# A change to a kernel

A Trainium2 kernel in Tile. Each change is traced through the code before it is run; then its result is given, and at the end why.

## The inputs

From the reference program:

~~~python
D_MODEL = 1024
BATCH = 1
SEQ = 1024
DEPTH = 2
F32 = jnp.float32
GDN_HEADS = 6
GDN_DK = 64
GDN_DV = 64
GDN_CONV = 5
GDN_CHUNK = 64
GDN_QK_W = GDN_HEADS * GDN_DK
GDN_W = GDN_HEADS * GDN_DV
GDN_QKV_W = 2 * GDN_QK_W + GDN_W
MLA_HEADS = 6
MLA_NOPE = 64
MLA_ROPE = 32
MLA_V = 64
MLA_Q_RANK = 192
MLA_KV_RANK = 128
MLA_QBLOCK = 128
ROPE_THETA = 10000.0
MLA_W = MLA_HEADS * MLA_V
RWKV_HEADS = 4
RWKV_HD = 64
RWKV_DECAY_LORA = 64
RWKV_ICLR_LORA = 64
RWKV_W = RWKV_HEADS * RWKV_HD
RWKV_SHIFT_W = 3 * RWKV_W + RWKV_DECAY_LORA + RWKV_ICLR_LORA
RWKV_LN_EPS = 64e-5
D_MIX = GDN_W + MLA_W + RWKV_W
NORM_EPS = 1e-6
N_IN = sum(width for _, width in IN_LAYOUT)
DEPTH_2 = 1
N_META = 16
D_CONV = D_MODEL
CONV_WIDTH = 31
HG_HEADS = 8
HG_DK = 128
HG_DV = D_MODEL // HG_HEADS
D_HK = HG_HEADS * HG_DK
D_HV = HG_HEADS * HG_DV
CHUNK = 64
EPS = 1e-6
SPLIT_SIZES = (D_CONV, D_CONV, D_CONV, D_HK, D_HK, D_HV, D_HV, D_MODEL, D_MODEL)
_first_inputs = second_inputs
def setup_inputs(seed=0):
    out = dict(first_inputs(seed))
    for name, value in second_inputs(seed + 1).items():
        if name != "x":
            out[name + "_2"] = value
    return out
def setup_inputs(seed=0):
    import zlib
    import numpy as np
    out = dict(_drawn_inputs(seed))
    spreads = {}
    factors = {'gdn_norm_g': 3.007,
     'mla_q_norm_g': 8.0,
     'mla_kv_norm_g': 8.0,
     'rwkv_k_k': 3.812,
     'rwkv_k_a': 3.398,
     'rwkv_ln_g': 4.195,
     'rwkv_ln_b': 3.82}
    for name, (base, spread) in spreads.items():
        noise = np.random.default_rng([zlib.crc32(name.encode()), seed]).standard_normal(out[name].shape)
        drawn = base * np.exp(spread * noise) if base else spread * noise
        out[name] = jnp.asarray(drawn.astype(out[name].dtype))
    for name, factor in factors.items():
        out[name] = (out[name] * factor).astype(out[name].dtype)
    return out
~~~

## The kernel

This version passes the check below. Parts that the changes do not touch are left out, as marked.

~~~python
import math
from contextlib import ExitStack
import numpy as np
import concourse.bacc as bacc
import concourse.bass as bass
import concourse.tile as tile
from concourse import mybir
from concourse._compat import with_exitstack
from concourse.bass_utils import run_bass_kernel_spmd
F32 = mybir.dt.float32
F32R = mybir.dt.float32r
I32 = mybir.dt.int32
# ... lines 13 to 15 left out
PSUM = bass.MemoryType.PSUM
DRAM = bass.MemoryType.DRAM
T = 1024
NST = 16
CH = 64
HALVES = [slice(0, 512), slice(512, 1024)]
def constants():
    cols, at = [], {}
# ... lines 24 to 27 left out
        at[name] = (sum(c.shape[1] for c in cols), a.shape[1])
# ... lines 29 to 31 left out
    gt = (i64[:, None] > i64[None, :]).astype(np.float32)
# ... lines 33 to 40 left out
    lt = gt.T
# ... lines 42 to 71 left out
class K:
# ... lines 73 to 75 left out
    def pool(self, name, bufs=1, **kw):
        return self.ctx.enter_context(self.tc.tile_pool(name=name, bufs=bufs, **kw))
    def c(self, name):
        a, n = CAT[name]
        return self.cst[:, a : a + n]
    def psum(self, ex, **banks):
        return [
            ex.enter_context(self.tc.tile_pool(name=self.name(nm), bufs=b, space=PSUM, reuse_waits="tile"))
            for nm, b in banks.items()
        ]
# ... lines 86 to 88 left out
def b3(ap, n):
    return ap.unsqueeze(2).broadcast_to([ap.shape[0], ap.shape[1], n])
def rsqrt_to(k, out, src, bias_eps, bias_ln="zero", scale=1.0):
    nc = k.nc
    nc.scalar.activation(out, src, AF.Ln, bias=k.c(bias_eps), scale=scale)
    nc.scalar.activation(out, out, AF.Exp, bias=k.c(bias_ln), scale=-0.5)
def gdn_prep(k, misc, prm, eg_dram):
# ... lines 96 to 119 left out
    ps = k.ps.tile([128, 512], F32, tag="mm", name=k.name("ps"))
# ... lines 121 to 127 left out
    gs = k.small.tile([128, 2, 96], F32, tag="gs", name=k.name("gs"))
    ex = k.small.tile([128, 3, 96], F32, tag="ex", name=k.name("ex"))
    pv = ps.rearrange("p (s f) -> p s f", f=32)
    for d in range(2):
        h = slice(d * 64, d * 64 + 64)
        for kind in range(2):
            o = 12 * kind + 6 * d
            src = pv[h, :, o : o + 6].rearrange("p s (h z) -> p h s z", z=2)
            if d:
                src = src[:, :, :, ::-1]
            nc.vector.tensor_copy(gs[h, kind, :].rearrange("p (h s z) -> p h s z", h=3, z=2), src)
    ps2 = k.ps.tile([128, 512], F32, tag="mm", name=k.name("ps"))
    for i, m in enumerate(("trif", "mseg", "bones")):
        nc.tensor.matmul(ps2[:, i * 96 : i * 96 + 96], lhsT=k.c(m), rhs=gs[:, 0, :], start=True, stop=True)
    nc.scalar.activation(ex.rearrange("p a b -> p (a b)"), ps2[:, :288], AF.Exp)
    return gs, ex
def conv5(k, eng, out, pad, w):
# ... lines 145 to 219 stand in the diff
                for z in range(2):
# ... lines 221 to 230 stand in the diff
        o = lan[p] if q < 2 else lan[p].rearrange("p r c -> p c r")
# ... lines 232 to 239 stand in the diff
        p = slice(q * 32, q * 32 + 32)
        i0 = (q % 2) * 32
        src = xl[p] if q < 2 else xl[p].rearrange("p r c -> p c r")
# ... lines 243 to 258 stand in the diff
        for j in range(16):
            nn = b * 16 + j
            c = slice(j * 32, j * 32 + 32)
            nc.tensor.matmul(ps[0:32, c], lhsT=w[32:64, nn, :], rhs=xt[32:64, nn, 32:64], start=True, stop=True)
            nc.tensor.matmul(ps[96:128, c], lhsT=w[64:96, nn, :], rhs=xt[64:96, nn, 0:32], start=True, stop=True, tile_position=(64, 96))
# ... lines 264 to 354 stand in the diff
    nc = k.nc
    nl = lan.shape[0]
    x = pool.tile([nl, 32, 32], F32, tag="xl", name=k.name("xl"))
    nc.gpsimd.memset(x, 0.0)
    nc.gpsimd.memset(x.rearrange("p r c -> p (r c)")[:, ::33], 1.0)
    eng.tensor_scalar(x[:, 1:, 0:1], lan[:, 1:, 0:1], -1.0, None, op0=ALU.mult)
    for j in range(1, 31):
        m = 31 - j
        eng.tensor_scalar(x[:, j + 1 :, j : j + 1], lan[:, j + 1 :, j : j + 1], -1.0, None, op0=ALU.mult)
        t = pool.tile([nl, 256], F32, tag="lt", name=k.name("lt"))[:, : m * j].rearrange("p (r c) -> p r c", c=j)
# ... lines 365 to 375 left out
def load_shifted(k, raw, prm, i, c0, tag, pool=None):
    nc, g = k.nc, k.g
    pad = g.tile([128, T + 2], F32, tag="t4", name=k.name("pad"))
# ... lines 379 to 384 left out
def rwkv_prep(k, raw_wdad, prm):
# ... lines 386 to 388 left out
    c0, hw0, ha0, hka, oka, hrk = pc[:, 0:7], pc[:, 7:11], pc[:, 11:15], pc[:, 15:17], pc[:, 17:19], None
# ... lines 390 to 398 left out
    for sl in HALVES:
        nc.scalar.activation(wa[0:64, sl], wa[0:64, sl], AF.Tanh)
    return dict(c0=c0, hw0=hw0, ha0=ha0, hka=hka, oka=oka, hrk=hr, wa=wa)
def rwkv_features(k, gi, raw, prm, P):
    nc, g = k.nc, k.g
    n = k.name
    gs = slice(gi, gi + 1)
# ... lines 406 to 409 left out
    for sl in HALVES:
        sq = g.tile([128, 512], F32, tag="sq", name=n("sq"))
        nc.scalar.activation(sq, k_[:, sl], AF.Square, scale=prm("k_k")[:, gs])
        ps = k.ps.tile([128, 512], F32, tag="mm", name=n("ps"))
        nc.tensor.matmul(ps, lhsT=k.c("bones"), rhs=sq, start=True, stop=True)
# ... lines 415 to 417 left out
    return dict(r=r_, k=k_, v=v_, kk=kk, kms=kms)
# ... lines 419 to 421 left out
    gs = slice(gi, gi + 1)
# ... lines 423 to 429 left out
    for sl in HALVES:
        ps = k.ps.tile([128, 512], F32, tag="mm", name=n("ps"))
        nc.tensor.matmul(ps, lhsT=w2a2[0:64, d, gi * 128 : gi * 128 + 128], rhs=P["wa"][0:64, sl], start=True, stop=True)
        nc.scalar.activation(lw[:, sl], ps, AF.Tanh, bias=P["hw0"][:, ix : ix + 1], scale=0.5)
        ps = k.ps.tile([128, 512], F32, tag="mm", name=n("ps"))
        nc.tensor.matmul(ps, lhsT=w2a2[64:128, d, gi * 128 : gi * 128 + 128], rhs=P["wa"][64:128, sl], start=True, stop=True)
# ... lines 436 to 442 left out
    cv = v3(cum)
# ... lines 444 to 447 left out
    for sl in HALVES:
# ... lines 449 to 473 left out
            ps = k.ps.tile([128, 512], F32, tag="mm", name=n("ps"))
# ... lines 475 to 481 left out
    lanx = g.tile([128, 32, 32], F32, tag="lan", name=n("lan"))
    lan = lanx[0:64]
# ... lines 484 to 489 left out
    xl = lane_inverse(k, nc.vector, g, lan)
# ... lines 491 to 495 left out
        ps = k.ps.tile([128, 512], F32, tag="mm", name=n("ps"))
        for j in range(4):
            nc.tensor.transpose(ps[:, j * 128 : j * 128 + 128], rkf[:, b * 4 + j], k.c("ident"))
        nc.scalar.activation(flat(vz[up, cs]), ps[up], AF.Copy)
        ps = k.ps.tile([128, 512], F32, tag="mm", name=n("ps"))
        for j in range(4):
            c = b * 4 + j
            nc.tensor.transpose(ps[0:64, j * 128 : j * 128 + 128], v_[:, c * 64 : c * 64 + 64], k.c("ident"))
        nc.scalar.activation(flat(vz[0:64, cs]), ps[0:64], AF.Copy)
        ps = k.ps.tile([128, 512], F32, tag="mm", name=n("ps"))
        for j in range(4):
            nc.tensor.transpose(ps[:, j * 128 : j * 128 + 128], kbf[:, b * 4 + j], k.c("ident"))
        nc.scalar.activation(flat(kbt[:, cs]), ps, AF.Copy)
    xt = ga
# ... lines 510 to 520 left out
        ns = slice(b * 16, b * 16 + 16)
        ps = k.ps.tile([128, 512], F32, tag="mm", name=n("ps"))
# ... lines 523 to 528 left out
        ps = k.ps.tile([128, 512], F32, tag="mm", name=n("ps"))
# ... lines 530 to 537 left out
        ps = k.ps.tile([128, 512], F32, tag="mm", name=n("ps"))
# ... lines 539 to 545 left out
            ps = k.ps.tile([128, 512], F32, tag="mm", name=n("ps"))
# ... lines 547 to 551 left out
            ps = k.ps.tile([128, 512], F32, tag="mm", name=n("ps"))
# ... lines 553 to 558 left out
        cc = slice((c % 8) * 64, (c % 8) * 64 + 64)
# ... lines 560 to 562 left out
                ps = k.ps.tile([128, 512], F32, tag="mm", name=n("psz"))
# ... lines 564 to 566 left out
            ps = k.ps.tile([128, 512], F32, tag="mm", name=n("psh"))
# ... lines 568 to 595 left out
    gs = slice(gi, gi + 1)
    bon, kms = F["v"], F["kms"]
    nc.vector.scalar_tensor_tensor(kms, kms, P["hrk"][:, gs], F["r"], op0=ALU.mult, op1=ALU.mult)
    for sl in HALVES:
        ps = k.ps.tile([128, 512], F32, tag="mm", name=n("ps"))
        nc.tensor.matmul(ps, lhsT=k.c("bones"), rhs=kms[:, sl], start=True, stop=True)
        nc.vector.tensor_tensor(bon[:, sl], ps, bon[:, sl], op=ALU.mult)
    for sl in HALVES:
        ps = k.ps.tile([128, 512], F32, tag="mm", name=n("ps"))
        nc.tensor.matmul(ps, lhsT=k.c("bones"), rhs=ys[:, sl], start=True, stop=True)
        nc.vector.scalar_tensor_tensor(ys[:, sl], ps, -1.0 / 64, ys[:, sl], op0=ALU.mult, op1=ALU.add)
        sq = g.tile([128, 512], F32, tag="sq", name=n("sq"))
        nc.scalar.activation(sq, ys[:, sl], AF.Square)
        ps = k.ps.tile([128, 512], F32, tag="mm", name=n("ps"))
        nc.tensor.matmul(ps, lhsT=k.c("bones"), rhs=sq, start=True, stop=True)
# ... lines 611 to 648 left out
def mla(k, raw, prm, wuq, wukv, cs_d, y_out):
    nc, g = k.nc, k.g
    n = k.name
    lo, hi = slice(0, 64), slice(64, 128)
# ... lines 653 to 662 left out
    for sl in HALVES:
# ... lines 664 to 666 left out
        split_hi_lo(k, kh[R, sl], kl[R, sl], kr[R], lo_eng="dve")
    for sl in HALVES:
        s0 = g.tile([128, 512], F32, tag="sq", name=n("sq"))
# ... lines 670 to 672 left out
        ps = k.mS.tile([128, 512], F32, tag="S", name=n("ps"))
        nc.tensor.matmul(ps, lhsT=k.c("ones"), rhs=s0, start=True, stop=False)
        nc.tensor.matmul(ps, lhsT=k.c("ones")[lo], rhs=s1[lo], start=False, stop=True)
# ... lines 676 to 678 left out
        s0 = g.tile([128, 512], F32, tag="sq", name=n("sq"))
        nc.scalar.activation(s0, ckv[:, sl], AF.Square)
        ps = k.mS.tile([128, 512], F32, tag="S", name=n("ps"))
        nc.tensor.matmul(ps, lhsT=k.c("ones"), rhs=s0, start=True, stop=True)
        rsqrt_to(k, s0, ps, "eps6", scale=1.0 / 128)
        nc.vector.scalar_tensor_tensor(ckv[:, sl], ckv[:, sl], prm("kvng"), s0, op0=ALU.mult, op1=ALU.mult)
    for hp in range(3):
# ... lines 686 to 694 left out
            ps = k.mT.tile([128, 512], F32, tag="T", name=n("ps"))
# ... lines 696 to 701 left out
        for z in range(2):
            zr = slice(z * 64, z * 64 + 64)
            for sl in HALVES:
                ps = k.mS.tile([128, 512], F32, tag="S", name=n("ps"))
# ... lines 706 to 712 left out
                ps = k.mS.tile([128, 512], F32, tag="S", name=n("ps"))
# ... lines 714 to 716 left out
            sums = g.tile([128, 8, 2], F32, tag="sums", name=n("sums"))
            for t in range(8):
                ts = slice(t * 128, t * 128 + 128)
                pss = [k.mS.tile([128, 512], F32, tag="S", name=n("pss")) for _ in range(2)]
# ... lines 721 to 730 left out
                if t % 4 == 0:
                    pso = k.mo.tile([128, 512], F32, tag="o", name=n("pso"))
                for b in range(2):
                    ps = k.mT.tile([128, 512], F32, tag="T", name=n("ps"))
                    pt = g.tile([128, 512], F32, tag="pt", name=n("pt"))
                    for j in range(4):
                        kt = b * 4 + j
                        nc.tensor.transpose(ps[:, j * 128 : j * 128 + 128], p[:, kt * 128 : kt * 128 + 128], k.c("ident"))
# ... lines 739 to 753 left out
        for b, sl in enumerate(HALVES):
            ps = k.mT.tile([128, 512], F32, tag="T", name=n("ps"))
            for j in range(4):
                nc.tensor.transpose(ps[:, j * 128 : j * 128 + 128], rr[:, b * 4 + j].rearrange("p h e -> p (h e)"), k.c("ident"))
            nc.vector.tensor_tensor(y[:, sl], y[:, sl], ps, op=ALU.mult)
        nc.sync.dma_start(y_out[hp], y)
def split_hi_lo(k, hi, lo, src, hi_eng="act", lo_eng="pool"):
    nc = k.nc
    if hi_eng == "act":
        nc.scalar.activation(hi, src, AF.Copy)
    else:
        nc.vector.tensor_copy(hi, src)
    e = nc.gpsimd if lo_eng == "pool" else nc.vector
    e.tensor_tensor(lo, src, hi.bitcast(F32), op=ALU.subtract)
# ... lines 768 to 791 stand in the diff
def rstd_rows(k, pool, x, ntile=8):
    nc = k.nc
    n = k.name
    ps = k.ps.tile([128, 512], F32, tag="mm", name=n("ps"))
    for i in range(8):
        sq = pool.tile([128, T], F32, tag="nsq", name=n("nsq"))
        nc.scalar.activation(sq, x[i], AF.Square)
# ... lines 799 to 802 left out
    r = pool.tile([128, 8], F32, tag="rstd", name=n("rstd"))
    e = pool.tile([128, 8], F32, tag="rexp", name=n("rexp"))
# ... lines 805 to 808 left out
def spread_rows(k, pool, r, hf):
    nc = k.nc
    n = k.name
    ps = k.ps.tile([128, 512], F32, tag="mm", name=n("ps"))
    for j in range(4):
        dg = pool.tile([128, 128], F32, tag="dg", name=n("dg"))
        nc.vector.tensor_scalar(dg, k.c("ident"), r[:, hf * 4 + j : hf * 4 + j + 1], None, op0=ALU.mult)
# ... lines 816 to 820 left out
    for hf, sl in enumerate(HALVES):
        ps = spread_rows(k, pool, r, hf)
        for i in range(8):
            t = pool.tile([128, 512], F32, tag="nt", name=k.name("nt"))
# ... lines 825 to 835 left out
def hgrn_head(k, h, w4, hh, hl, prm, lbp, out_d):
# ... lines 837 to 840 left out
    sg = g.tile([128, T], F32, tag="sg", name=n("sg"))
# ... lines 842 to 847 left out
    lb, omlb = lbp
# ... lines 849 to 855 left out
    vt = g.tile([128, 9, 128], F32, tag="vt", name=n("vt"))
# ... lines 857 to 864 left out
    for src, dst in ((vi, vt), (e, kt)):
        for bk in range(2):
            ps = k.ps.tile([128, 512], F32, tag="mm", name=n("ps"))
            for j in range(4):
                c = NM + (bk * 4 + j) * 128
                nc.tensor.transpose(ps[:, j * 128 : j * 128 + 128], src[:, c : c + 128], k.c("ident"))
# ... lines 871 to 983 left out
def second(k, x_in, prm_d, prm_at, fng, meta, w_in, w_conv, w_rec, w_out, cw, out):
    tc, nc = k.tc, k.nc
    n = k.name
    with ExitStack() as lx:
        pool = lambda nm, **kw: lx.enter_context(tc.tile_pool(name=n(nm), bufs=1, reuse_waits="tile", **kw))
# ... lines 989 to 991 left out
        pf = lambda nm: prm[:, prm_at[nm][0] : prm_at[nm][0] + prm_at[nm][1]]
# ... lines 993 to 999 left out
        m, e0, e1, lb, omlb = (lbt[:, i] for i in range(5))
# ... lines 1001 to 1009 left out
        with ExitStack() as hx:
            k.ps, k.pso, k.psd = k.psum(hx, ps=4, pso=2, psd=2)
            hp_ = hx.enter_context(tc.tile_pool(name=n("h2"), bufs=1, reuse_waits="tile"))
            hh = hp_.tile([128, 8, T2], F32R, name=n("hh"))
            hl = hp_.tile([128, 8, T2], F32R, name=n("hl"))
            with tc.tile_pool(name=n("nx2"), bufs=1, reuse_waits="tile") as nx:
# ... lines 1016 to 1040 left out
                nc.scalar.activation(mq, mt, AF.Square)
                ps = k.ps.tile([128, 512], F32, tag="mm", name=n("ps"))
                for i in range(8):
                    nc.tensor.matmul(ps[:, 0:NM], lhsT=k.c("ones"), rhs=mq[:, i], start=i == 0, stop=i == 7)
                rsqrt_to(k, mr, ps[:, 0:NM], "eps6", scale=1.0 / 1024)
                nc.vector.tensor_tensor(mt, mt, mr.unsqueeze(1).broadcast_to([128, 8, NM]), op=ALU.mult)
# ... lines 1047 to 1053 stand in the diff
                        nc.scalar.activation(st, ps, fn)
                        nc.sync.dma_start(dst[:, i * 512 : i * 512 + 512], st)
                    return evac
                with tc.tile_pool(name=n("hg"), bufs=1, reuse_waits="tile") as g:
                    k.g = Tagged(g, dict(ua=1, pad=2, co=2, cw=2, q=1, sg=1, f=1, vi=1, b=1, kk=1, vt=1, kt=1, e=1, qe=1, el=1, acc=1, d=2, o=1, S=2, sq=1))
                    for i in range(8):
# ... lines 1060 to 1063 left out
                        pad = k.g.tile([128, T2 + 14], F32, tag="pad", name=n("pad"))
# ... lines 1065 to 1076 left out
                    for i in range(2):
                        t = g.tile([128, NCK, 128], F32, name=n("attn"))
                        nc.gpsimd.memset(t, 0.0)
                        k.attn.append(t)
                    for h in range(8):
                        hgrn_head(k, h, [w_in[24 + 8 * a + h] for a in range(4)], hh, hl, pf, (lb, omlb), rd[h])
                    for i in range(8):
                        dense(k, w_in[16 + i], hh, hl, spill(sz[i], AF.Silu), P2)
                    for i in range(8):
                        dense(k, w_in[56 + i], hh, hl, spill(sm[i], AF.Sigmoid), P2)
                    for i in range(8):
# ... lines 1088 to 1094 stand in the diff
                for i in range(8):
                    hi = tp.tile([128, T], F32R, tag="hi", name=n("hi"))
                    lo = tp.tile([128, T], F32R, tag="lo", name=n("lo"))
                    src = get(i)
                    for sl in HALVES:
                        split_hi_lo(k, hi[:, sl], lo[:, sl], src[:, sl], lo_eng="pool" if i % 2 else "dve")
                    his.append(hi)
                    los.append(lo)
                return his, los
# ... lines 1104 to 1114 left out
            for hf, sl in enumerate(HALVES):
                ps = spread_rows(k, tp, r, hf)
                for i in range(8):
                    nc.vector.scalar_tensor_tensor(cs[i][:, sl], cs[i][:, sl], pf("lng")[:, i : i + 1], ps, op0=ALU.mult, op1=ALU.mult)
            def get(i):
                z = tp.tile([128, T], F32, tag="z", name=n("z"))
                nc.sync.dma_start(z, sz[i])
                nc.scalar.activation(cs[i], cs[i], AF.Silu, bias=pf("lnb")[:, i : i + 1])
# ... lines 1123 to 1135 stand in the diff
            for i in range(8):
                t = tp.tile([128, T], F32, tag="c", name=n("mg"))
                z = tp.tile([128, T], F32, tag="z", name=n("z"))
                nc.sync.dma_start(z, sm[i])
                dense8(w_conv[i], hl1, lambda j, sl, ps: nc.vector.tensor_tensor(t[:, sl], ps, z[:, sl], op=ALU.mult))
                mg.append(t)
# ... lines 1142 to 1146 left out
            for i in range(8):
                z = tp.tile([128, T], F32, tag="z", name=n("z"))
                nc.sync.dma_start(z, sr[i])
                def evac(j, sl, ps):
                    nc.vector.tensor_tensor(z[:, sl], ps, z[:, sl], op=ALU.mult)
                    nc.gpsimd.tensor_tensor(mg[i][:, sl], mg[i][:, sl], z[:, sl], op=ALU.add)
# ... lines 1153 to 1166 left out
def lay_prm2(inp):
    q = lambda x: inp[x + "_2"]
    out, at = [], {}
    for nm, v in (("ng", q("norm_g")[0]), ("cb", q("conv_b")[0]), ("lng", q("ln_g")[0]), ("lnb", q("ln_b")[0]),
                  ("lb0", q("lb_logits")[0]), ("lb1", q("lb_logits")[1]), ("gng", q("gnorm_g")[0]), ("fg", q("final_g")),
                  ("fng", inp["final_norm_g"])):
        at[nm] = (sum(c.shape[1] for c in out), 8)
        out.append(v.reshape(8, 128).T)
    return np.ascontiguousarray(np.concatenate(out, 1)), at
NT1 = 27
class Tagged:
    def __init__(self, pool, bufs):
# ... lines 1179 to 1185 stand in the diff
    q = lambda x: inp[x][L]
    out, at = [], {}
    def put(nm, a):
        a = np.asarray(a, np.float32)
        if a.shape[0] < 128:
            a = np.concatenate([a, np.zeros((128 - a.shape[0], a.shape[1]), np.float32)])
        at[nm] = (sum(c.shape[1] for c in out), a.shape[1])
        out.append(a)
# ... lines 1194 to 1234 left out
TI = dict(misc=0, gdn=1, wdad=10, rw=11, cq0=17, ckv=18, gate=19)
# ... lines 1236 to 1241 left out
def layer(k, L, x_in, x_out, prm_d, prm_at, w_in, w_out, wuq, wukv, cs, last_norm=None):
    tc, nc = k.tc, k.nc
    n = k.name
    with ExitStack() as lx:
        pool = lambda nm, **kw: lx.enter_context(tc.tile_pool(name=n(nm), bufs=1, reuse_waits="tile", **kw))
        lp = pool("lp")
        k.small = lp
        prm = lp.tile([128, prm_d.shape[1]], F32, tag="prm", name=n("prm"))
        nc.sync.dma_start(prm, prm_d)
        k.rm = lp.tile([128, T], F32, tag="rm", name=n("rm"))
        nc.sync.dma_start(k.rm, k.rm_d[0])
        pf = lambda nm: prm[:, prm_at[nm][0] : prm_at[nm][0] + prm_at[nm][1]]
        dp = pool("dp", space=DRAM)
        proj = [dp.tile([128, T], F32, name=n("proj")) for _ in range(NT1)]
# ... lines 1256 to 1262 stand in the diff
            with tc.tile_pool(name=n("nx"), bufs=1, reuse_waits="tile") as nx:
                tp = Tagged(nx, dict(x=8, nsq=2, rstd=1, rexp=1, dg=2, nt=4))
                xs = []
                for i in range(8):
                    t = tp.tile([128, T], F32, tag="x", name=n("x"))
                    nc.sync.dma_start(t, x_in[i])
                    xs.append(t)
# ... lines 1270 to 1283 stand in the diff
                    misc = rows.tile([128, T], F32, tag="misc", name=n("misc"))
                    nc.sync.dma_start(misc, proj[0])
                    gs, ex = gdn_prep(k, misc, pf, eg)
# ... lines 1287 to 1294 stand in the diff
        with ExitStack() as px:
            rps, rpo, k.mS, k.mT, k.mo = k.psum(px, rps=3, rpo=1, mS=2, mT=1, mo=1)
            rp, mp = (px.enter_context(tc.tile_pool(name=n(x), bufs=1, reuse_waits="tile")) for x in "rm")
            rt, mt = Tagged(rp, RWKV_BUFS), Tagged(mp, MLA_BUFS)
            k.g, k.ps, k.pso = rt, rps, rpo
            P = rwkv_prep(k, proj[TI["wdad"]], pf)
            w2a2 = pf("w2a2").rearrange("p (d c) -> p d c", d=2)
            for gi in range(2):
                F = rwkv_features(k, gi, [proj[TI["rw"] + 3 * gi + a] for a in range(3)], pf, P)
                yt = rt.tile([128, T], F32, tag="f4", name=n("ys"))
                for d in range(2):
                    rwkv_unit(k, gi, d, F, pf, P, w2a2, yt)
                rwkv_finish(k, gi, F, pf, P, yt, ys[6 + gi])
            k.g = mt
# ... lines 1309 to 1315 stand in the diff
                y = k.wp.tile([128, T], F32, tag="y", name=n("y"))
                sg = k.wp.tile([128, T], F32, tag="sg", name=n("sg"))
                nc.sync.dma_start(y, ys[i])
                nc.sync.dma_start(sg, proj[TI["gate"] + i])
                nc.vector.tensor_tensor(y, y, sg, op=ALU.mult)
                for sl in HALVES:
                    split_hi_lo(k, mh[:, i, sl], ml[:, i, sl], y[:, sl], lo_eng="pool" if i % 2 else "dve")
            for i in range(8):
                x = k.wp.tile([128, T], F32, tag="x", name=n("x"))
                nc.sync.dma_start(x, x_in[i])
                def evac(hf, sl, ps):
                    nc.vector.tensor_tensor(x[:, sl], x[:, sl], ps, op=ALU.add)
                    if hf == 1:
                        nc.sync.dma_start(x_out[i], x)
                dense(k, w_out[i], mh, ml, evac)
@with_exitstack
def hybrid_kernel(ctx, tc, A, at1, at2, out):
# ... lines 1333 to 1344 left out
    with tc.tile_pool(name="rows0", bufs=1, reuse_waits="tile") as rows:
# ... lines 1346 to 1389 left out
~~~

## The check

Each version is built for the chip and then run in the instruction-level simulator with its race detector on. The run must end, and the outputs must be finite and agree with the reference within bounds. A version can fail by a data race, a semaphore race, a deadlock, NaN or inf, wrong values, a read of memory that it has not written, or a refusal by the build. The simulator fills memory that was never written with NaN and refuses most reads of bytes that still belong to an earlier tile. Tile gives a tile its slot at its first write; tiles of one tag take their slots in the order in which the code first writes them, while other ready work may be reordered; a deadlock over slots is found when the kernel is built.

## Change 1, to the kernel above

~~~diff
--- before.py
+++ after.py
@@ -145,75 +145,81 @@
     eng.tensor_scalar(out, pad[:, 0:T], w[:, 0:1], None, op0=ALU.mult)
     for j in range(1, 5):
         eng.scalar_tensor_tensor(out, pad[:, j : j + T], w[:, j : j + 1], out, op0=ALU.mult, op1=ALU.add)
-def gdn_unit(k, hp, raw, prm, gs, ex, eg_dram, y_out):
+def halves_of(g, name):
+    t = [g.tile([128, 16, CH], F32, tag="b4", name=name) for _ in range(2)]
+    def view(lo, n=1):
+        v = t[lo // 16][:, lo % 16 : lo % 16 + n]
+        return v if n > 1 else v[:, 0]
+    return view
+def gdn_front(k, hp, raw, prm, gs, ex, eg_dram):
     nc, g = k.nc, k.g
     n = k.name
-    kq = g.tile([128, 2, 2, T], F32, tag="kq", name=n("kq"))
-    v2 = g.tile([128, 2, T], F32, tag="b8", name=n("v2"))
-    conv = {}
-    for i, nm in enumerate("qkv"):
+    k2, q2 = (g.tile([128, 2, T], F32, tag="b8", name=n(x)) for x in ("k2", "q2"))
+    def conv(i, dst):
         pad = g.tile([128, T + 4], F32, tag="pad", name=n("pad"))
         nc.gpsimd.memset(pad[:, 0:2], 0.0)
         nc.gpsimd.memset(pad[:, T + 2 : T + 4], 0.0)
         nc.sync.dma_start(pad[:, 2 : T + 2], raw[i])
-        c = v2[:, 0, :] if nm == "v" else g.tile([128, T], F32, tag="cv", name=n("cv"))
         w = prm("cw")[:, (hp * 3 + i) * 5 : (hp * 3 + i) * 5 + 5]
-        conv5(k, nc.vector, c, pad, w)
-        for hf in range(2):
-            sl = slice(hf * 512, hf * 512 + 512)
-            nc.scalar.activation(c[:, sl], c[:, sl], AF.Silu)
-        conv[nm] = c
-    for i, nm in enumerate("kq"):
-        c = conv[nm]
-        for hf in range(2):
-            sl = slice(hf * 512, hf * 512 + 512)
-            sq = g.tile([128, 512], F32, tag="sq", name=n("sq"))
-            nc.scalar.activation(sq, c[:, sl], AF.Square)
+        conv5(k, nc.vector, dst, pad, w)
+        nc.scalar.activation(dst, dst, AF.Silu)
+    conv(1, k2[:, 0])
+    conv(0, q2[:, 0])
+    sqs = [g.tile([128, T + 4], F32, tag="pad", name=n("sq"))[:, :T] for _ in range(2)]
+    for c, sq, lb in ((k2, sqs[0], "zero"), (q2, sqs[1], "lnq")):
+        nc.scalar.activation(sq, c[:, 0], AF.Square)
+        for sl in HALVES:
             ps = k.ps.tile([128, 512], F32, tag="mm", name=n("ps"))
-            nc.tensor.matmul(ps, lhsT=k.c("bones"), rhs=sq, start=True, stop=True)
-            rsqrt_to(k, sq, ps, "eps6", "lnq" if nm == "q" else "zero")
-            nc.vector.tensor_tensor(kq[:, i, 0, sl], c[:, sl], sq, op=ALU.mult)
-        nc.sync.dma_start(kq[0:64, i, 1, :], kq[64:128, i, 0, :])
-        nc.sync.dma_start(kq[64:128, i, 1, :], kq[0:64, i, 0, :])
-    nc.sync.dma_start(v2[0:64, 1, :], v2[64:128, 0, :])
-    nc.sync.dma_start(v2[64:128, 1, :], v2[0:64, 0, :])
-    def stacked(src):
-        f = g.tile([128, NST, 2, CH], F32, tag="b8", name=n("f2"))
-        nc.vector.tensor_copy(f[:, :, 0, :], src[:, 0, :].rearrange("p (c i) -> p c i", i=CH))
-        nc.vector.tensor_copy(f[:, :, 1, :], src[:, 1, :].rearrange("p (c i) -> p c i", i=CH)[:, ::-1, :])
-        return f.rearrange("p s a i -> p s (a i)")
-    kf = stacked(kq[:, 0])
-    vf = stacked(v2)
+            nc.tensor.matmul(ps, lhsT=k.c("bones"), rhs=sq[:, sl], start=True, stop=True)
+            nc.scalar.activation(sq[:, sl], ps, AF.Ln, bias=k.c("eps6"))
+    for c, sq, lb in ((k2, sqs[0], "zero"), (q2, sqs[1], "lnq")):
+        nc.scalar.activation(sq, sq, AF.Exp, bias=k.c(lb), scale=-0.5)
+        nc.vector.tensor_tensor(c[:, 0], c[:, 0], sq, op=ALU.mult)
+        nc.sync.dma_start(c[0:64, 1, :], c[64:128, 0, :])
+        nc.sync.dma_start(c[64:128, 1, :], c[0:64, 0, :])
+    cv = g.tile([128, T + 4], F32, tag="pad", name=n("cv"))[:, :T]
+    conv(2, cv)
     gam, kdf, ge = (ex[:, i, hp * 32 : hp * 32 + 32] for i in range(3))
     gv, beta = (gs[:, i, hp * 32 : hp * 32 + 32] for i in range(2))
-    gk = g.tile([128, 32, CH], F32, tag="b8", name=n("gk"))
-    kd = g.tile([128, 32, CH], F32, tag="b8", name=n("kd"))
-    vt = g.tile([128, 32, CH], F32, tag="b8", name=n("vt"))
-    for src, which in ((kf, 0), (vf, 1)):
+    kdb = k.small.tile([128, 32], F32, tag="kdb", name=n("kdb"), bufs=2)
+    nc.gpsimd.tensor_tensor(kdb, kdf, beta, op=ALU.mult)
+    def transposed(f, evac):
+        fl = f.rearrange("p s a i -> p s (a i)")
         for b in range(4):
             ps = k.ps.tile([128, 512], F32, tag="mm", name=n("ps"))
             for j in range(4):
-                nc.tensor.transpose(ps[:, j * 128 : j * 128 + 128], src[:, b * 4 + j, :], k.c("ident"))
-            pv = ps.rearrange("p (n d) -> p n d", d=CH)
-            ns = slice(b * 8, b * 8 + 8)
-            if which == 0:
-                nc.vector.tensor_tensor(gk[:, ns], pv, b3(gam[:, ns], CH), op=ALU.mult)
-                nc.vector.tensor_tensor(kd[:, ns], pv, b3(kdf[:, ns], CH), op=ALU.mult)
-            else:
-                nc.scalar.activation(vt[:, ns], pv, AF.Copy)
-    pt = g.tile([128, 32, CH], F32, tag="b8", name=n("pt"))
+                nc.tensor.transpose(ps[:, j * 128 : j * 128 + 128], fl[:, b * 4 + j, :], k.c("ident"))
+            evac(b * 8, ps.rearrange("p (n d) -> p n d", d=CH))
+    ch = lambda ap: ap.rearrange("p (c i) -> p c i", i=CH)
+    kf = g.tile([128, NST, 2, CH], F32, tag="b8", name=n("kf"))
+    nc.vector.tensor_copy(kf[:, :, 0, :], ch(k2[:, 0]))
+    nc.gpsimd.tensor_copy(kf[:, :, 1, :], ch(k2[:, 1])[:, ::-1, :])
+    gk, kd = halves_of(g, n("gk")), halves_of(g, n("kd"))
+    def evac_k(i, pv):
+        nc.vector.tensor_tensor(gk(i, 8), pv, b3(gam[:, i : i + 8], CH), op=ALU.mult)
+        nc.vector.tensor_tensor(kd(i, 8), pv, b3(kdb[:, i : i + 8], CH), op=ALU.mult)
+    transposed(kf, evac_k)
+    vf = g.tile([128, NST, 2, CH], F32, tag="b8", name=n("vf"))
+    nc.vector.tensor_copy(vf[:, :, 0, :], ch(cv))
+    nc.sync.dma_start(vf[0:64, ::-1, 1, :], ch(cv[64:128]))
+    nc.sync.dma_start(vf[64:128, ::-1, 1, :], ch(cv[0:64]))
+    vt = halves_of(g, n("vt"))
+    transposed(vf, lambda i, pv: nc.scalar.activation(vt(i, 8), pv, AF.Copy))
+    pt = halves_of(g, n("pt"))
     am = g.tile([128, 32, CH], F32, tag="b8", name=n("am"))
     tri = k.c("tri").unsqueeze(1).broadcast_to([128, 8, CH])
     nmk = k.c("nmask").unsqueeze(1).broadcast_to([128, 8, CH])
-    kqv = kq.rearrange("p a z (c i) -> p a z c i", i=CH)
+    kv, qv = (x.rearrange("p z (c i) -> p z c i", i=CH) for x in (k2, q2))
     for b in range(4):
         ns = slice(b * 8, b * 8 + 8)
+        pb = pt(b * 8, 8)
         gt = g.tile([128, 8, CH], F32, tag="gt", name=n("gt"))
         nc.gpsimd.tensor_tensor(gt, tri, b3(gv[:, ns], CH), op=ALU.mult)
         ps = k.ps.tile([128, 512], F32, tag="mm", name=n("ps"))
         nc.tensor.matmul(ps, lhsT=k.c("mseg"), rhs=gt.rearrange("p n i -> p (n i)"), start=True, stop=True)
-        nc.scalar.activation(pt[:, ns], ps.rearrange("p (n i) -> p n i", i=CH), AF.Exp)
-        for a, dst in ((0, am), (1, pt)):
+        nc.scalar.activation(pb, ps.rearrange("p (n i) -> p n i", i=CH), AF.Exp)
+        nc.gpsimd.tensor_tensor(pb, pb, b3(beta[:, ns], CH), op=ALU.mult)
+        for x, dst in ((kv, am[:, ns]), (qv, pb)):
             ps = k.ps.tile([128, 512], F32, tag="mm", name=n("ps"))
             for j in range(4):
                 s = b * 4 + j
@@ -221,10 +227,9 @@
                     for d, c in ((0, s), (1, 15 - s)):
                         h = slice(d * 64, d * 64 + 64)
                         o = (j * 2 + z) * 64
-                        nc.tensor.matmul(ps[h, o : o + 64], lhsT=kqv[h, 0, z, c], rhs=kqv[h, a, z, c], start=True, stop=True)
-            nc.vector.tensor_tensor(dst[:, ns], ps.rearrange("p (n i) -> p n i", i=CH), pt[:, ns], op=ALU.mult)
-        nc.gpsimd.tensor_tensor(pt[:, ns], pt[:, ns], nmk, op=ALU.mult)
-        nc.gpsimd.tensor_tensor(am[:, ns], am[:, ns], b3(beta[:, ns], CH), op=ALU.mult)
+                        nc.tensor.matmul(ps[h, o : o + 64], lhsT=kv[h, z, c], rhs=x[h, z, c], start=True, stop=True)
+            nc.vector.tensor_tensor(dst, ps.rearrange("p (n i) -> p n i", i=CH), pb, op=ALU.mult)
+        nc.gpsimd.tensor_tensor(pb, pb, nmk, op=ALU.mult)
     lan = g.tile([128, 32, 32], F32, tag="lan", name=n("lan"))
     for q in range(4):
         p = slice(q * 32, q * 32 + 32)
@@ -232,8 +237,7 @@
         i0 = (q % 2) * 32
         nc.vector.transpose(o, am[p].rearrange("p n i -> p i n")[:, i0 : i0 + 32, :])
     xl = lane_inverse(k, nc.vector, g, lan)
-    xt = g.tile([128, 32, CH], F32, tag="b8", name=n("xt"))
-    xn = g.tile([128, 32, 32], F32, tag="xn", name=n("xn"))
+    xt = am
     nc.gpsimd.memset(xt[32:64, :, 0:32], 0.0)
     nc.gpsimd.memset(xt[64:96, :, 32:64], 0.0)
     for q in range(4):
@@ -243,16 +247,16 @@
         nc.vector.transpose(xt[p].rearrange("p n i -> p i n")[:, i0 : i0 + 32, :], src)
         if q in (0, 3):
             src = xl[p].rearrange("p r c -> p c r") if q == 0 else xl[p]
-            nc.vector.transpose(xn[p].rearrange("p n c -> p c n"), src)
-    w = g.tile([128, 32, 32], F32, tag="lan", name=n("w"))
+            nc.vector.transpose(lan[p].rearrange("p n c -> p c n"), src)
+    w = lan
     for b in range(2):
         ns = slice(b * 16, b * 16 + 16)
         ps = k.ps.tile([128, 512], F32, tag="mm", name=n("ps"))
         for j in range(16):
             nn = b * 16 + j
             c = slice(j * 32, j * 32 + 32)
-            nc.tensor.matmul(ps[32:64, c], lhsT=am[0:32, nn, 32:64], rhs=xn[0:32, nn, :], start=True, stop=True)
-            nc.tensor.matmul(ps[64:96, c], lhsT=am[96:128, nn, 0:32], rhs=xn[96:128, nn, :], start=True, stop=True, tile_position=(96, 64))
+            nc.tensor.matmul(ps[32:64, c], lhsT=am[0:32, nn, 32:64], rhs=lan[0:32, nn, :], start=True, stop=True)
+            nc.tensor.matmul(ps[64:96, c], lhsT=am[96:128, nn, 0:32], rhs=lan[96:128, nn, :], start=True, stop=True, tile_position=(96, 64))
         for p in (slice(32, 64), slice(64, 96)):
             nc.scalar.activation(w[p, ns], ps[p].rearrange("p (n c) -> p n c", c=32), AF.Copy, scale=-1.0)
         ps = k.ps.tile([128, 512], F32, tag="mm", name=n("ps"))
@@ -264,91 +268,88 @@
         pv = ps.rearrange("p (n c) -> p n c", c=32)
         nc.scalar.activation(xt[0:32, ns, 32:64], pv[0:32], AF.Copy)
         nc.scalar.activation(xt[96:128, ns, 0:32], pv[96:128], AF.Copy)
-    u0 = g.tile([128, 32, CH], F32, tag="b8", name=n("u0"))
-    wt = g.tile([128, 32, CH], F32, tag="b8", name=n("wt"))
     for b in range(4):
-        ns = slice(b * 8, b * 8 + 8)
         for which in range(2):
             ps = k.ps.tile([128, 512], F32, tag="mm", name=n("ps"))
             for j in range(8):
                 nn = b * 8 + j
                 for d in range(2):
                     h = slice(d * 64, d * 64 + 64)
-                    l, r = (xt, vt) if which == 0 else (gk, xt)
-                    nc.tensor.matmul(ps[h, j * 64 : j * 64 + 64], lhsT=l[h, nn, :], rhs=r[h, nn, :], start=True, stop=True)
+                    l, r = (xt[h, nn, :], vt(nn)[h]) if which == 0 else (gk(nn)[h], xt[h, nn, :])
+                    nc.tensor.matmul(ps[h, j * 64 : j * 64 + 64], lhsT=l, rhs=r, start=True, stop=True)
             pv = ps.rearrange("p (n d) -> p n d", d=CH)
-            if which == 0:
-                nc.vector.tensor_tensor(u0[:, ns], pv, b3(beta[:, ns], CH), op=ALU.mult)
-            else:
-                nc.scalar.activation(wt[:, ns], pv, AF.Copy)
-    qg = g.tile([128, 2, T], F32, tag="b8", name=n("qg"))
-    for d in range(2):
-        for z in range(2):
+            nc.scalar.activation((vt, gk)[which](b * 8, 8), pv, AF.Copy)
+    for z in range(2):
+        e = g.tile([128, T + 4], F32, tag="pad", name=n("eg"))[:, :T]
+        for d in range(2):
             row = d * 6 + hp * 2 + (z if d == 0 else 1 - z)
-            nc.sync.dma_start(qg[d * 64 : d * 64 + 64, z, :], eg_dram[row, :].partition_broadcast(64))
-    for z in range(2):
-        for hf in range(2):
-            sl = slice(hf * 512, hf * 512 + 512)
-            nc.vector.tensor_tensor(qg[:, z, sl], qg[:, z, sl], kq[:, 1, z, sl], op=ALU.mult)
-    os_ = g.tile([128, T], F32, tag="cv", name=n("os"))
+            nc.sync.dma_start(e[d * 64 : d * 64 + 64], eg_dram[row, :].partition_broadcast(64))
+        nc.vector.tensor_tensor(q2[:, z], q2[:, z], e, op=ALU.mult)
+    return dict(u0=vt, wt=gk, kd=kd, pt=pt, qg=q2, ge=ge)
+def gdn_scan(k, F, prm, y_out):
+    nc, g = k.nc, k.g
+    n = k.name
+    u0, wt, kd, pt, qg, ge = (F[x] for x in ("u0", "wt", "kd", "pt", "qg", "ge"))
+    os_ = g.tile([128, T + 4], F32, tag="pad", name=n("os"))[:, :T]
     S = None
     for s in range(NST):
-        nu = g.tile([128, 2, CH], F32, tag="nu", name=n("nu"), bufs=2)
+        nu = g.tile([128, 2, CH], F32, tag="nu", name=n("nu"))
         if S is None:
+            nc.vector.tensor_scalar(nu, u0(0, 2), -1.0, None, op0=ALU.mult)
+        else:
+            sg = g.tile([128, 2, CH], F32, tag="sg", name=n("sg"))
             for z in range(2):
-                nc.vector.tensor_scalar(nu[:, z], u0[:, z], -1.0, None, op0=ALU.mult)
-        else:
-            psw = k.ps.tile([128, 512], F32, tag="mm", name=n("psw"))
+                nc.gpsimd.tensor_scalar(sg[:, z], S[:, z], ge[:, 2 * s + z : 2 * s + z + 1], None, op0=ALU.mult)
+            psw = k.pss.tile([128, 512], F32, tag="sc", name=n("psw"))
             for z in range(2):
                 for d in range(2):
                     h = slice(d * 64, d * 64 + 64)
-                    nc.tensor.matmul(psw[h, z * 64 : z * 64 + 64], lhsT=wt[h, 2 * s + z, :], rhs=S[h, z, :], start=True, stop=True)
+                    nc.tensor.matmul(psw[h, z * 64 : z * 64 + 64], lhsT=wt(2 * s + z)[h], rhs=S[h, z, :], start=True, stop=True)
+            nc.vector.tensor_tensor(nu, psw[:, 0:128].rearrange("p (z e) -> p z e", e=CH), u0(2 * s, 2), op=ALU.subtract)
+        if s < 15:
+            pss = k.pss.tile([128, 512], F32, tag="sc", name=n("pss"))
             for z in range(2):
-                nc.vector.scalar_tensor_tensor(
-                    nu[:, z], psw[:, z * 64 : z * 64 + 64], beta[:, 2 * s + z : 2 * s + z + 1], u0[:, 2 * s + z],
-                    op0=ALU.mult, op1=ALU.subtract,
-                )
-        if s % 8 == 0:
-            pso = [k.pso.tile([128, 512], F32, tag="o", name=n("pso")) for _ in range(2)]
+                for d in range(2):
+                    h = slice(d * 64, d * 64 + 64)
+                    nc.tensor.matmul(pss[h, z * 64 : z * 64 + 64], lhsT=kd(2 * s + z)[h], rhs=nu[h, z, :], start=True, stop=True)
+            S2 = g.tile([128, 2, CH], F32, tag="S", name=n("S"))
+            pv = pss[:, 0:128].rearrange("p (z e) -> p z e", e=CH)
+            if S is None:
+                nc.vector.tensor_scalar(S2, pv, -1.0, None, op0=ALU.mult)
+            else:
+                nc.vector.tensor_tensor(S2, sg, pv, op=ALU.subtract)
+        if s % 4 == 0:
+            pso = k.pso.tile([128, 2, 256], F32, tag="o", name=n("pso"))
         for d in range(2):
             h = slice(d * 64, d * 64 + 64)
             c = s if d == 0 else 15 - s
-            cc = slice((c % 8) * 64, (c % 8) * 64 + 64)
+            cc = slice((c % 4) * 64, (c % 4) * 64 + 64)
             for z in range(2):
                 hd = z if d == 0 else 1 - z
                 oh = slice(hd * 64, hd * 64 + 64)
-                nc.tensor.matmul(pso[d][oh, cc], lhsT=nu[h, z, :], rhs=pt[h, 2 * s + z, :], start=True, stop=S is None)
+                nc.tensor.matmul(pso[oh, d, cc], lhsT=nu[h, z, :], rhs=pt(2 * s + z)[h], start=True, stop=S is None)
                 if S is not None:
-                    nc.tensor.matmul(pso[d][oh, cc], lhsT=S[h, z, :], rhs=qg[h, z, c * 64 : c * 64 + 64], start=False, stop=True)
+                    nc.tensor.matmul(pso[oh, d, cc], lhsT=S[h, z, :], rhs=qg[h, z, c * 64 : c * 64 + 64], start=False, stop=True)
         if s < 15:
-            pss = k.ps.tile([128, 512], F32, tag="mm", name=n("pss"))
-            for z in range(2):
-                for d in range(2):
-                    h = slice(d * 64, d * 64 + 64)
-                    nc.tensor.matmul(pss[h, z * 64 : z * 64 + 64], lhsT=kd[h, 2 * s + z, :], rhs=nu[h, z, :], start=True, stop=True)
-            S2 = g.tile([128, 2, CH], F32, tag="S", name=n("S"), bufs=2)
-            for z in range(2):
-                if S is None:
-                    nc.vector.tensor_scalar(S2[:, z], pss[:, z * 64 : z * 64 + 64], -1.0, None, op0=ALU.mult)
+            S = S2
+        if s % 4 == 3:
+            for d in range(2):
+                c0 = (s // 4 if d == 0 else 3 - s // 4) * 256
+                sl = slice(c0, c0 + 256)
+                if s < 8:
+                    nc.scalar.activation(os_[:, sl], pso[:, d], AF.Copy)
                 else:
-                    nc.vector.scalar_tensor_tensor(
-                        S2[:, z], S[:, z], ge[:, 2 * s + z : 2 * s + z + 1], pss[:, z * 64 : z * 64 + 64],
-                        op0=ALU.mult, op1=ALU.subtract,
-                    )
-            S = S2
-        if s == 7:
-            nc.scalar.activation(os_[:, 0:512], pso[0], AF.Copy)
-            nc.scalar.activation(os_[:, 512:], pso[1], AF.Copy)
-        if s == 15:
-            nc.vector.tensor_tensor(os_[:, 512:], os_[:, 512:], pso[0], op=ALU.add)
-            nc.vector.tensor_tensor(os_[:, 0:512], os_[:, 0:512], pso[1], op=ALU.add)
-    for hf in range(2):
-        sl = slice(hf * 512, hf * 512 + 512)
-        sq = g.tile([128, 512], F32, tag="sq", name=n("sq"))
+                    nc.vector.tensor_tensor(os_[:, sl], os_[:, sl], pso[:, d], op=ALU.add)
+    sqs = []
+    for sl in HALVES:
+        sq = g.tile([128, 512], F32, tag="fs", name=n("sq"))
         nc.scalar.activation(sq, os_[:, sl], AF.Square)
-        ps = k.ps.tile([128, 512], F32, tag="mm", name=n("ps"))
+        ps = k.pss.tile([128, 512], F32, tag="sc", name=n("ps"))
         nc.tensor.matmul(ps, lhsT=k.c("bones"), rhs=sq, start=True, stop=True)
-        rsqrt_to(k, sq, ps, "eps6", scale=1.0 / 64)
+        nc.scalar.activation(sq, ps, AF.Ln, bias=k.c("eps6"), scale=1.0 / 64)
+        sqs.append(sq)
+    for sl, sq in zip(HALVES, sqs):
+        nc.scalar.activation(sq, sq, AF.Exp, bias=k.c("zero"), scale=-0.5)
         nc.vector.scalar_tensor_tensor(os_[:, sl], os_[:, sl], prm("gng"), sq, op0=ALU.mult, op1=ALU.mult)
     nc.sync.dma_start(y_out, os_)
 def lane_inverse(k, eng, pool, lan):
@@ -768,24 +769,25 @@
 def load_weight(k, wsrc):
     nc, wp = k.nc, k.wp
     n = k.name
-    wr = wp.tile([128, 8, 128], F32, tag="wr", name=n("wr"))
-    wh = wp.tile([128, 8, 128], F32R, tag="wh", name=n("wh"))
-    wl = wp.tile([128, 8, 128], F32R, tag="wl", name=n("wl"))
-    nc.sync.dma_start(wr, wsrc)
-    split_hi_lo(k, wh, wl, wr)
-    return wh, wl
-def product(k, ps, wh, wl, xh, xl, sl, first=True, last=True):
+    his, los = [], []
+    for c in range(2):
+        wr, wh, wl = (wp.tile([128, 4, 128], dt, tag=t, name=n(t)) for t, dt in (("wr", F32), ("wh", F32R), ("wl", F32R)))
+        nc.sync.dma_start(wr, wsrc[:, c * 4 : c * 4 + 4])
+        split_hi_lo(k, wh, wl, wr)
+        his.append(wh)
+        los.append(wl)
+    return (lambda i: his[i // 4][:, i % 4]), (lambda i: los[i // 4][:, i % 4])
+def product(k, ps, w, x, sl):
     nc = k.nc
     for i in range(8):
-        for a, b in ((wh, xh), (wh, xl), (wl, xh)):
-            nc.tensor.matmul(
-                ps, lhsT=a[:, i, :], rhs=b[:, i, sl],
-                start=first and i == 0 and a is wh and b is xh, stop=last and i == 7 and a is wl)
+        for a, b in ((0, 0), (0, 1), (1, 0)):
+            nc.tensor.matmul(ps, lhsT=w[a](i), rhs=x[b](i)[:, sl], start=i == 0 and a == b, stop=i == 7 and a == 1)
 def dense(k, wsrc, xh, xl, evac, pieces=HALVES):
-    wh, wl = load_weight(k, wsrc)
+    w = load_weight(k, wsrc)
+    x = (lambda i: xh[:, i]), (lambda i: xl[:, i])
     for hf, sl in enumerate(pieces):
         ps = k.psd.tile([128, 512], F32, tag="d", name=k.name("psd"))[:, : sl.stop - sl.start]
-        product(k, ps, wh, wl, xh, xl, sl)
+        product(k, ps, w, x, sl)
         evac(hf, sl, ps)
 def col_sums(k, x, ps, first=True):
     pass
@@ -1047,7 +1049,7 @@
                 nc.vector.tensor_tensor(mt, mt, b3(pf("ng"), NM), op=ALU.mult)
                 split_hi_lo(k, hh[:, :, 0:NM], hl[:, :, 0:NM], mt, lo_eng="dve")
             with tc.tile_pool(name=n("w2"), bufs=1, reuse_waits="tile") as wpool:
-                k.wp = Tagged(wpool, dict(wr=1, wh=2, wl=2, st=2))
+                k.wp = Tagged(wpool, dict(wr=1, wh=3, wl=3, st=2))
                 def spill(dst, fn):
                     def evac(i, sl, ps):
                         st = k.wp.tile([128, 512], F32, tag="st", name=n("st"))
@@ -1088,7 +1090,7 @@
                         dense(k, w_in[64 + i], hh, hl, spill(sr[i], AF.Sigmoid), P2)
         with tc.tile_pool(name=n("fin"), bufs=1, reuse_waits="tile") as g, ExitStack() as px:
             k.ps, k.psd = k.psum(px, ps=4, psd=3)
-            k.wp = Tagged(g, dict(wr=1, wh=2, wl=2, c=8, z=2, nsq=1, rstd=2, rexp=2, dg=2, hi=8, lo=8, nt=2))
+            k.wp = Tagged(g, dict(wr=2, wh=4, wl=4, c=8, z=2, nsq=1, rstd=2, rexp=2, dg=2, hi=8, lo=8, nt=2))
             tp = k.wp
             def split_all(get):
                 his, los = [], []
@@ -1123,13 +1125,11 @@
                 nc.vector.tensor_tensor(cs[i], cs[i], z, op=ALU.mult)
                 return cs[i]
             def dense8(wt, hl_, evac):
-                his, los = hl_
-                wh, wl = load_weight(k, wt)
+                w = load_weight(k, wt)
+                x = tuple((lambda i, t=t: t[i]) for t in hl_)
                 for hf, sl in enumerate(HALVES):
                     ps = k.psd.tile([128, 512], F32, tag="d", name=n("psd"))
-                    for i in range(8):
-                        for a, b in ((wh, his), (wh, los), (wl, his)):
-                            nc.tensor.matmul(ps, lhsT=a[:, i, :], rhs=b[i][:, sl], start=i == 0 and a is wh and b is his, stop=i == 7 and a is wl)
+                    product(k, ps, w, x, sl)
                     evac(hf, sl, ps)
             hl1 = split_all(get)
             mg = []
@@ -1179,7 +1179,7 @@
         self.pool, self.bufs = pool, bufs
     def tile(self, shape, dt, tag, name, bufs=None):
         return self.pool.tile(shape, dt, tag=tag, name=name, bufs=bufs or self.bufs[tag])
-GDN_BUFS = dict(b8=7, kq=1, pad=1, cv=2, sq=1, gt=1, lan=1, xn=1, xl=1, lt=1)
+GDN_BUFS = dict(b8=4, b4=13, pad=3, fs=1, gt=1, lan=1, xl=1, lt=1, nu=2, sg=2, S=2)
 RWKV_BUFS = dict(f4=6, sq=1, t4=3, ec=1, rk=2, kb=1, ga=1, gb=2, kbt=1, vz=2, zwt=1, av=1, lan=1, xl=1, lt=1, H=2, ht=2, wa=1)
 MLA_BUFS = dict(mc=1, cq0=1, ckv=1, wa=1, wb=1, wk=1, sq=1, rt=1, v=1, y=1, qf=1, qh=1, ql=1, kh=1, kl=1, sums=2, m=4, p=2, pt=3, rs=2)
 def lay_prm1(inp, L):
@@ -1256,7 +1256,7 @@
         ys = [dp.tile([128, T], F32, name=n("yd")) for _ in range(8)]
         eg = dp.tile([12, T], F32, name=n("eg"))
         with ExitStack() as hx:
-            k.ps, k.pso, k.psd = k.psum(hx, ps=4, pso=2, psd=2)
+            k.ps, k.pss, k.pso, k.psd = k.psum(hx, ps=3, pss=2, pso=1, psd=2)
             hp_ = hx.enter_context(tc.tile_pool(name=n("h"), bufs=1, reuse_waits="tile"))
             hh = hp_.tile([128, 8, T], F32R, name=n("hh"))
             hl = hp_.tile([128, 8, T], F32R, name=n("hl"))
@@ -1270,14 +1270,14 @@
                 norm_split(k, tp, xs, pf("ng"), hh, hl)
             with ExitStack() as gx:
                 wpool = gx.enter_context(tc.tile_pool(name=n("w"), bufs=1, reuse_waits="tile"))
-                k.wp = Tagged(wpool, dict(wr=1, wh=2, wl=2, st=2))
+                k.wp = Tagged(wpool, dict(wr=1, wh=3, wl=3, st=2))
                 def proj_tile(i, fn=AF.Copy):
                     def evac(hf, sl, ps):
                         st = k.wp.tile([128, 512], F32, tag="st", name=n("st"))
                         nc.scalar.activation(st, ps, fn)
                         nc.sync.dma_start(proj[i][:, sl], st)
                     dense(k, w_in[i], hh, hl, evac)
-                for i in range(0, 10):
+                for i in range(0, 4):
                     proj_tile(i)
                 with tc.tile_pool(name=n("rows"), bufs=1, reuse_waits="tile") as rows:
                     k.rows = rows
@@ -1287,8 +1287,11 @@
                 with tc.tile_pool(name=n("g"), bufs=1, reuse_waits="tile") as g:
                     k.g = Tagged(g, GDN_BUFS)
                     for hp in range(3):
-                        gdn_unit(k, hp, [proj[1 + 3 * hp + a] for a in range(3)], pf, gs, ex, eg, ys[hp])
-                    for i in range(10, 19):
+                        F = gdn_front(k, hp, [proj[1 + 3 * hp + a] for a in range(3)], pf, gs, ex, eg)
+                        gdn_scan(k, F, pf, ys[hp])
+                        for i in range(4 + 3 * hp, 7 + 3 * hp):
+                            proj_tile(i)
+                    for i in range(13, 19):
                         proj_tile(i)
                     for i in range(19, 27):
                         proj_tile(i, AF.Silu)
@@ -1309,7 +1312,7 @@
             mla(k, [proj[0], proj[TI["cq0"]], proj[TI["ckv"]]], pf, wuq, wukv, cs, ys[3:6])
         with tc.tile_pool(name=n("o"), bufs=1, reuse_waits="tile") as g, ExitStack() as px:
             (k.psd,) = k.psum(px, psd=2)
-            k.wp = Tagged(g, dict(wr=2, wh=2, wl=2, y=2, sg=2, x=2))
+            k.wp = Tagged(g, dict(wr=2, wh=4, wl=4, y=2, sg=2, x=2))
             mh = g.tile([128, 8, T], F32R, name=n("mh"))
             ml = g.tile([128, 8, T], F32R, name=n("ml"))
             for i in range(8):
~~~

### Trace

1. Hunks, in order.
- `gdn_unit` is split into `gdn_front` and `gdn_scan`. Tags `kq`, `cv`, `sq`, `xn` go; `b4`, `fs`, `sg` and `kdb` come; `pad` now also holds `sq`, `cv`, `eg` and `os`.
- `beta` is folded into `kdb` and `pb`; `vf` is filled partly by reversed DMAs.
- `xt = am`, `w = lan`, and `xn` lives in `lan`; `u0` overwrites `vt`, `wt` overwrites `gk`, `qg` overwrites `q2`.
- Scan: `psw` and `pss` move to `k.pss`; `pso` becomes one `[128, 2, 256]` tile; the final norm is split into a Ln loop and an Exp loop.
- `load_weight` yields two half tiles per tag; `product` and `dense8` use lambdas.
- `wh`/`wl` bufs become 3, 4, 3, 4; `GDN_BUFS` is rewritten; PSUM is ps=3, pss=2, pso=1, psd=2; projections are interleaved with the head pairs.

2. PSUM count: 3+2+1+2 = 8 banks, and `pso` is 2×256×4 = 2048 bytes, one bank. It fits.

3. Tag `pad`, 3 slots, in write order: pad(k) slot A, pad(q) slot B, sq0 slot C. sq1 needs a released slot; pad(k) is released after its `conv5`, which depends on nothing later. pad(v) takes pad(q)'s slot. `cv` needs a slot while pad(v) and sq1 live; sq0 is released after `tensor_tensor(c[:, 0], c[:, 0], sq)` for k, which precedes it. The two `eg` tiles and `os` follow with at most three live. No cycle.

4. Tag `b8`, 4 slots: k2, q2, kf, vf fill them. `am` needs a fifth; kf is released after `transposed(kf, evac_k)`, which needs only `b4` and `mm` slots. k2 and q2 stay live, as the gram matmuls need. Tag `b4` holds gk, kd, vt, pt, two tiles each, 8 of 13. These close.

5. Weights with wh=3: one `dense` holds 2 slots of `wh`; the next takes the third and waits for the previous last `product`, which is written earlier. `wr=1` is released after `split_hi_lo`. In `product`, `start=i == 0 and a == b` is true only for (0,0), and `stop` only for (1,0) at i=7. `t=t` binds the lambdas in `dense8`. Correct.

6. Projection order: hp=0 reads proj[1..3], from `range(0, 4)`. After hp=0 come 4–6, after hp=1 7–9, after hp=2 10–12, then 13–26. Every tile is written before its reader.

7. SBUF: new `g` holds b8 32 KiB, b4 52, pad 3×4112 bytes, fs 2, gt 2, lan 4, xl 4, lt 1, nu/sg/S 3, about 112 KiB. The old pool held 56+16+4+8+2+2+4+4+4+1+2, about 103 KiB. `wpool` falls from 4+8+8+4 = 24 to 2+6+6+4 = 18. Net growth is about 3 KiB; the full total cannot be formed from the printed lines.

8. Algebra. `pb` rows are partitions, so `beta` now scales the row index of both `am` and `pt`. The old `am` was row-scaled the same way. Old nu = beta·(psw − X·vt); new nu drops beta, and both consumers, `kd` (via `kdb`) and `pt`, carry it on the contracted partition index. `sg - pv` equals the old `S*ge - pss`. `am` reads `pb` before the q pass overwrites it, in program order. Equal.

9. Aliases. The memsets on `xt` hit am[32:64, :, 0:32] and am[64:96, :, 32:64], and the transposes fill the diagonal blocks. The off-diagonal reads `am[0:32, nn, 32:64]` and `am[96:128, nn, 0:32]` are overwritten only after the second matmul group of the same `ns`. `lan` quadrants 0 and 3 hold xn, quadrants 1 and 2 hold w: disjoint. `vt` and `gk` are overwritten per block after that block's matmuls. These close. The reversed DMAs put chunk 15−s of the other half at step s, as `stacked` did; the last dim stays 64 contiguous elements.

10. Tag `fs`, `fs=1`, final norm. Trip 1: sq0 takes the single slot, Square, matmul, Ln. Trip 2: `sq = g.tile([128, 512], F32, tag="fs", ...)` is first written by Square and needs a slot. Is sq0 released by then? It is kept in `sqs` and read in the second loop: `activation(sq, sq, AF.Exp, ...)` and `scalar_tensor_tensor(os_[:, sl], os_[:, sl], prm("gng"), sq, ...)`. In the text these stand after sq1's Square. Their data inputs are sq0 after Ln, `os_[:, 0:512]` and `gng`; sq1's chain touches `os_[:, 512:]` and a second `sc` slot. The first write of sq0 precedes that of sq1, so the tag's order holds, and the Exp and multiply on sq0 are other ready work that may be moved ahead. Then sq0 is released and sq1 gets the slot. No cycle on the printed lines.

11. `pso` in one bank. Before, `pso[0]` and `pso[1]` were two tiles in two banks. Now, at s=0, z=0: `matmul(pso[oh, d, cc], lhsT=nu[h, z, :], rhs=pt(..)[h])` for d=0 reads partitions 0–63 and writes partitions 0–63, columns 0–63. For d=1 the operands sit on partitions 64–127, another row tile, and z=1 gives hd=0, so the output is again partitions 0–63, columns 256+192..319+192 of the same bank. So two row tiles write the same bank × quadrants. Tighter still, d=0 z=1 writes partitions 64–127 and the next matmul, d=1 z=0, has hd=1 and writes partitions 64–127 from rows 64–127: adjacent instructions on TensorE.

12. What orders them? Tile gives two TensorE instructions queue order only. The Trainium skill, "PSUM — Partial Sum Buffer", states that different row tiles may not access one bank at once, that software must synchronize them, and that two such writes of one tiling mode into one bank × quadrant raise the collision error. Matmuls starting in program order does not keep row tiles from overlapping. In `psw`, `pss` and the gram tiles the output slice is `h`, so the row tiles land in different quadrants; only `pso` crosses them through `oh`. No wait stands between d=0 and d=1. This occurs on every step, from s=0 of hp=0.

13. Accumulation bits in `pso`: each start/stop pair is adjacent, so a later `start=True` clears only finished groups. Columns: s=0..3 give d=0 chunks 0–3 → `os_[0:256]`, d=1 chunks 15–12 → `os_[768:1024]`; s=7 fills 256–511 and 512–767; s=11 and 15 add. All written before read.

14. Weighing. The build should succeed: slots close in steps 3–5 and 10, `fs=1` being the remaining risk of a build-time deadlock, and space grows little. The first fault then met is step 12, unordered TensorE writes from two row tiles into one bank × quadrant, present on every schedule. The forecast is a PSUM bank conflict reported as a data race.

Verdict before the run: it fails with a data race (chance of passing: 17 in 100).

### Result

The version failed with a data race.

~~~text
PsumBankConflict: PSUM bank conflict (core 0): PE WRITE(pso_244_1444) and the earlier PE WRITE(pso_244_1444) both use PSUM bank 5, partitions 64-95, and nothing orders them: the earlier instruction is PE instruction #1040 and engine PE is only synchronized with PE instructions through #986. PSUM collision: two Tensor Engine matmuls from different row tiles (stationary operands at SBUF partitions 0 and 64, tiling mode 64x64) write the same PSUM bank quadrant (partitions 64-127 and 64-127) without ordering. The PE array runs different row tiles of one tiling mode concurrently; on trn2 this is NRT error 1004 (PSUM_COLLISION) at 4 or more fp32 columns per matmul and silently wrong sums at 1-2 columns.
Prior Instruction I-1446 :  PE Matmult out=[dt.float32@pso_244_1444_set+32768:[[512, 64], [1, 64]]] in=[dt.float32@pt_176_830_set+64:[[1024, 64], [1, 64]], dt.float32@nu_241_1435_set+64:[[128, 64], [1, 64]]] start_tensor_calc=True stop_tensor_calc=True tile_size=(64, 64) tile_position=(0, 64) 
Current Instruction I-1447 :  PE Matmult out=[dt.float32@pso_244_1444_set+33216:[[512, 64], [1, 64]]] in=[dt.float32@pt_176_830_set+65536:[[1024, 64], [1, 64]], dt.float32@nu_241_1435_set+8192:[[128, 64], [1, 64]]] start_tensor_calc=True stop_tensor_calc=True tile_size=(64, 64) tile_position=(64, 64) 
~~~

## Trying a fix

Steps 11 and 12 found it: I-1446 is row tile 0 with z=1 and I-1447 row tile 64 with z=0, both writing partitions 64-127 of `pso_244_1444` in bank 5. A repair can give each `d` its own bank; `pss=1` pays for `pso=2`, because `psw` and `pss` alternate through `nu` and `S2`.

~~~diff
--- before.py
+++ after.py
@@ -320,5 +320,5 @@
                 nc.vector.tensor_tensor(S2, sg, pv, op=ALU.subtract)
         if s % 4 == 0:
-            pso = k.pso.tile([128, 2, 256], F32, tag="o", name=n("pso"))
+            pso = [k.pso.tile([128, 256], F32, tag="o", name=n("pso")) for _ in range(2)]
         for d in range(2):
             h = slice(d * 64, d * 64 + 64)
@@ -328,7 +328,7 @@
                 hd = z if d == 0 else 1 - z
                 oh = slice(hd * 64, hd * 64 + 64)
-                nc.tensor.matmul(pso[oh, d, cc], lhsT=nu[h, z, :], rhs=pt(2 * s + z)[h], start=True, stop=S is None)
+                nc.tensor.matmul(pso[d][oh, cc], lhsT=nu[h, z, :], rhs=pt(2 * s + z)[h], start=True, stop=S is None)
                 if S is not None:
-                    nc.tensor.matmul(pso[oh, d, cc], lhsT=S[h, z, :], rhs=qg[h, z, c * 64 : c * 64 + 64], start=False, stop=True)
+                    nc.tensor.matmul(pso[d][oh, cc], lhsT=S[h, z, :], rhs=qg[h, z, c * 64 : c * 64 + 64], start=False, stop=True)
         if s < 15:
             S = S2
@@ -338,7 +338,7 @@
                 sl = slice(c0, c0 + 256)
                 if s < 8:
-                    nc.scalar.activation(os_[:, sl], pso[:, d], AF.Copy)
+                    nc.scalar.activation(os_[:, sl], pso[d], AF.Copy)
                 else:
-                    nc.vector.tensor_tensor(os_[:, sl], os_[:, sl], pso[:, d], op=ALU.add)
+                    nc.vector.tensor_tensor(os_[:, sl], os_[:, sl], pso[d], op=ALU.add)
     sqs = []
     for sl in HALVES:
@@ -1257,5 +1257,5 @@
         eg = dp.tile([12, T], F32, name=n("eg"))
         with ExitStack() as hx:
-            k.ps, k.pss, k.pso, k.psd = k.psum(hx, ps=3, pss=2, pso=1, psd=2)
+            k.ps, k.pss, k.pso, k.psd = k.psum(hx, ps=3, pss=1, pso=2, psd=2)
             hp_ = hx.enter_context(tc.tile_pool(name=n("h"), bufs=1, reuse_waits="tile"))
             hh = hp_.tile([128, 8, T], F32R, name=n("hh"))
~~~

Each bank of `pso` now receives writes from one row tile only, and the next group's tiles wait for the evacuation. PSUM stays at 3+1+2+2 = 8 banks. With one `sc` slot, `nu` frees `psw` before `pss` is written, `S2` frees `pss`, and Ln frees each norm tile, so no cycle arises. SBUF is unchanged. What remains is a fault after the first scan that the early stop hid, such as one in the aliases or reversed DMAs. Chance of passing: 86 in 100.

The patched version passed the check.

The pass confirms that the change's slots, aliases, `beta` folding and projection order hold once each `pso[d]` has its own bank; the patched version was not run on a chip. It cures the fault. It gives up the one-bank `pso` and the second `sc` slot. Within one scan and its norm the single slot adds no wait: `psw` and `pss` already alternate, and in the final norm `fs=1` already makes the second half's Square, and so its matmul, wait until the first half's `sq` is released, which comes after its Ln. No other printed place needs mending.

## Why change 1 failed

The rule comes from the Trainium skill, "PSUM — Partial Sum Buffer": two TensorE writes from different row tiles of one tiling mode into one bank × quadrant collide unless synchronized, disjoint columns included. A chip would be harmed: at 64 columns per matmul the page gives error 1004. The original kernel had the same crossing through `oh`; its two tiles `pso[d]` in two banks protected it, since each was written from one row tile `h`.

The trace in hindsight. Steps 11 and 12 decided it and hold. The claim in step 12 that the collision occurs "on every step" was not run beyond s=0. The doubt over `fs=1` in steps 10 and 14 is settled: the failing version built, and the patched version keeps `fs=1` and passes. The SBUF total left unformed in step 7 fits, since the build accepted it. Step 8 is borne out: the patched version keeps the folding of `beta` into `kdb` and `pb` and agrees with the reference. The trace named no second fault, and none showed.

To carry over. When a change packs several PSUM tiles into one bank, list for each matmul its operand start partition and its output partitions. Two row tiles of one tiling mode that write the same quadrant need separate banks, a wait or an explicit drain, even at disjoint columns.
